# Expert loop of the MoE: selection built one batch ahead on the vector engine, and the gathered-token handshake split in two

A Trainium2 kernel in raw Bass, reviewed for correctness before it was run.

## The reference

~~~python
import jax, jax.numpy as jnp
from jax import lax
import numpy as np
D_MODEL = 1024
BATCH = 1
SEQ = 256
DEPTH = 1
HEAD_DIM = 64
NSA_HEADS = D_MODEL // 128
NSA_KV_HEADS = 2
NSA_GROUP = NSA_HEADS // NSA_KV_HEADS
CMP_LEN = 32
CMP_STRIDE = 16
CMP_HIDDEN = 4 * HEAD_DIM
SLC_BLOCK = 64
SLC_TOPN = 16
WINDOW = 512
Q_BLOCK = 128
NSA_BRANCHES = 3
POOL_WINDOWS = (2, 4, 8, 16)
POOL_WIDTH = D_MODEL // 4
POOL_GROUP_DIM = POOL_WIDTH // 4
CONV_WIDTH = D_MODEL // 4
CONV_K = 3
N_BRANCHES = 3
NSA_Q_DIM = NSA_HEADS * HEAD_DIM
NSA_KV_DIM = 6 * NSA_KV_HEADS * HEAD_DIM
NSA_GATE_DIM = NSA_HEADS * NSA_BRANCHES
MERGE_GATE_DIM = N_BRANCHES * D_MODEL
IN_SIZES = (NSA_Q_DIM, NSA_KV_DIM, NSA_GATE_DIM, POOL_WIDTH, CONV_WIDTH, CONV_WIDTH, CONV_WIDTH, MERGE_GATE_DIM)
IN_DIM = NSA_Q_DIM + NSA_KV_DIM + NSA_GATE_DIM + POOL_WIDTH + 3 * CONV_WIDTH + MERGE_GATE_DIM
N_EXPERT_GROUPS = 4
EXPERTS_PER_GROUP = 8
N_EXPERTS = N_EXPERT_GROUPS * EXPERTS_PER_GROUP
EXPERT_TOP_K = 2
D_EXPERT = D_MODEL // 4
RMS_EPS = 1e-6
NEG_INF = -1e30
FORCE_SCORE = 1e30
kernel_name = 'nsa_pool_conv_hier_moe_hybrid'
def rms_norm(x, g):
    xf = x.astype(jnp.float32)
    y = xf * lax.rsqrt(jnp.mean(xf * xf, axis=-1, keepdims=True) + RMS_EPS)
    return (y * g.astype(jnp.float32)).astype(x.dtype)
def alibi_slopes(n_heads):
    return jnp.exp2(-8.0 * jnp.arange(1, n_heads + 1, dtype=jnp.float32) / n_heads)
def masked_softmax(s, mask):
    s = jnp.where(mask, s, NEG_INF)
    return jnp.where(mask, jax.nn.softmax(s, axis=-1), 0.0)
def compress_tokens(k, pe, w1, w2):
    B, T, G, Dh = k.shape
    n_sub = CMP_LEN // CMP_STRIDE
    n_cmp = T // CMP_STRIDE - n_sub + 1
    chunks = k.reshape(B, T // CMP_STRIDE, CMP_STRIDE, G, Dh)
    blocks = jnp.concatenate([chunks[:, i:i + n_cmp] for i in range(n_sub)], axis=2)
    blocks = blocks + pe[None, None, :, None, :]
    flat = blocks.transpose(0, 1, 3, 2, 4).reshape(B, n_cmp, G, CMP_LEN * Dh)
    return jax.nn.gelu(flat @ w1) @ w2
def nsa_mixer(q, kv, gate_logits, cmp_pe, cmp_w1, cmp_w2):
    B, T, _ = q.shape
    G, R, Dh = NSA_KV_HEADS, NSA_GROUP, HEAD_DIM
    q = q.reshape(B, T, G, R, Dh)
    kv = kv.reshape(B, T, 6, G, Dh)
    k_cmp = compress_tokens(kv[:, :, 0], cmp_pe[0], cmp_w1[0], cmp_w2[0])
    v_cmp = compress_tokens(kv[:, :, 1], cmp_pe[1], cmp_w1[1], cmp_w2[1])
    n_cmp = k_cmp.shape[1]
    cmp_end = (jnp.arange(n_cmp) * CMP_STRIDE + CMP_LEN - 1).astype(jnp.float32)
    n_slc = T // SLC_BLOCK
    n_sel = min(SLC_TOPN, n_slc)
    ratio = SLC_BLOCK // CMP_STRIDE
    lead = CMP_LEN // CMP_STRIDE - 1
    to_blocks = lambda a: a.reshape(B, n_slc, SLC_BLOCK, G, Dh).transpose(0, 3, 1, 2, 4)
    k_slc, v_slc = to_blocks(kv[:, :, 2]), to_blocks(kv[:, :, 3])
    pad = ((0, 0), (WINDOW, 0), (0, 0), (0, 0))
    k_win, v_win = jnp.pad(kv[:, :, 4], pad), jnp.pad(kv[:, :, 5], pad)
    gates = jax.nn.sigmoid(gate_logits).reshape(B, T, G, R, NSA_BRANCHES)
    slopes = alibi_slopes(NSA_HEADS).reshape(G, R)
    scale = HEAD_DIM ** -0.5
    b_ix = jnp.arange(B)[:, None, None, None]
    g_ix = jnp.arange(G)[None, :, None, None]
    blk_ids = jnp.arange(n_slc)
    n_qb = T // Q_BLOCK
    def block(args):
        qb, qq, gg = args
        t = qb * Q_BLOCK + jnp.arange(Q_BLOCK)
        tf = t.astype(jnp.float32)
        d_c = tf[:, None] - cmp_end[None, :]
        s = jnp.einsum('bqgrd,bcgd->bgrqc', qq, k_cmp).astype(jnp.float32) * scale - slopes[:, :, None, None] * d_c
        p_c = masked_softmax(s, d_c >= 0)
        o_c = jnp.einsum('bgrqc,bcgd->bqgrd', p_c.astype(v_cmp.dtype), v_cmp)
        imp = jnp.pad(p_c.sum(axis=2), ((0, 0), (0, 0), (0, 0), (lead, ratio * n_slc - n_cmp)))
        imp = sum(imp[..., o:o + ratio * n_slc:ratio] for o in range(ratio + lead))
        cur = t // SLC_BLOCK
        valid = blk_ids[None, :] <= cur[:, None]
        forced = (blk_ids[None, :] == 0) | (blk_ids[None, :] == cur[:, None]) | (blk_ids[None, :] == cur[:, None] - 1)
        score = jnp.where(forced, FORCE_SCORE, jnp.where(valid, imp, NEG_INF))
        _, idx = lax.top_k(score, n_sel)
        kb = k_slc[b_ix, g_ix, idx].reshape(B, G, Q_BLOCK, n_sel * SLC_BLOCK, Dh)
        vb = v_slc[b_ix, g_ix, idx].reshape(B, G, Q_BLOCK, n_sel * SLC_BLOCK, Dh)
        pos = (idx[..., None] * SLC_BLOCK + jnp.arange(SLC_BLOCK)).reshape(B, G, Q_BLOCK, n_sel * SLC_BLOCK)
        d_s = (t[:, None] - pos).astype(jnp.float32)
        s = jnp.einsum('bqgrd,bgqkd->bgrqk', qq, kb).astype(jnp.float32) * scale - slopes[None, :, :, None, None] * d_s[:, :, None]
        p_s = masked_softmax(s, (d_s >= 0)[:, :, None])
        o_s = jnp.einsum('bgrqk,bgqkd->bqgrd', p_s.astype(vb.dtype), vb)
        start = qb * Q_BLOCK
        kw = lax.dynamic_slice_in_dim(k_win, start, WINDOW + Q_BLOCK, axis=1)
        vw = lax.dynamic_slice_in_dim(v_win, start, WINDOW + Q_BLOCK, axis=1)
        pos_w = start - WINDOW + jnp.arange(WINDOW + Q_BLOCK)
        d_w = t[:, None] - pos_w[None, :]
        m_w = (pos_w[None, :] >= 0) & (d_w >= 0) & (d_w < WINDOW)
        s = jnp.einsum('bqgrd,bkgd->bgrqk', qq, kw).astype(jnp.float32) * scale - slopes[:, :, None, None] * d_w.astype(jnp.float32)
        p_w = masked_softmax(s, m_w)
        o_w = jnp.einsum('bgrqk,bkgd->bqgrd', p_w.astype(vw.dtype), vw)
        o = gg[..., 0:1] * o_c + gg[..., 1:2] * o_s + gg[..., 2:3] * o_w
        return o.reshape(B, Q_BLOCK, NSA_HEADS * Dh)
    qs = jnp.moveaxis(q.reshape(B, n_qb, Q_BLOCK, G, R, Dh), 1, 0)
    gs = jnp.moveaxis(gates.reshape(B, n_qb, Q_BLOCK, G, R, NSA_BRANCHES), 1, 0)
    out = lax.map(block, (jnp.arange(n_qb), qs, gs))
    return jnp.moveaxis(out, 0, 1).reshape(B, T, NSA_HEADS * Dh)
def pool_mixer(u, w_grp, scale):
    B, T, _ = u.shape
    ug = u.reshape(B, T, len(POOL_WINDOWS), POOL_GROUP_DIM).astype(jnp.float32)
    cs = jnp.pad(jnp.cumsum(ug, axis=1), ((0, 0), (1, 0), (0, 0), (0, 0)))
    t = jnp.arange(T)
    outs = []
    for g, w in enumerate(POOL_WINDOWS):
        lo = jnp.maximum(t + 1 - w, 0)
        cg = cs[:, :, g]
        cnt = (t + 1 - lo).astype(jnp.float32)
        outs.append((cg[:, 1:] - cg[:, lo]) / cnt[None, :, None] - ug[:, :, g])
    pooled = jnp.stack(outs, axis=2).astype(u.dtype)
    mixed = jnp.einsum('btgc,gcd->btgd', pooled, w_grp)
    return mixed.reshape(B, T, POOL_WIDTH) * scale
def short_conv_mixer(h, b_gate, c_gate, conv_w):
    z = c_gate * h
    y = lax.conv_general_dilated(z, conv_w[:, None, :], window_strides=(1,), padding=[(CONV_K - 1, 0)],
                                 dimension_numbers=('NWC', 'WIO', 'NWC'), feature_group_count=z.shape[-1])
    return b_gate * y
def hier_moe(x, wg, bg, we, be, w1, w3, w2):
    B, T, D = x.shape
    n_tok = B * T
    xt = x.reshape(n_tok, D)
    tok = jnp.arange(n_tok)
    g_logits = (xt @ wg + bg).astype(jnp.float32)
    g_prob = jax.nn.softmax(g_logits, axis=-1)
    g_sel = jnp.argmax(g_logits, axis=-1)
    e_logits = (xt @ we + be).astype(jnp.float32).reshape(n_tok, N_EXPERT_GROUPS, EXPERTS_PER_GROUP)
    e_in = e_logits[tok, g_sel]
    top_v, top_i = lax.top_k(e_in, EXPERT_TOP_K)
    top_w = jax.nn.softmax(top_v, axis=-1) * g_prob[tok, g_sel][:, None]
    expert_id = g_sel[:, None] * EXPERTS_PER_GROUP + top_i
    combine = jnp.einsum('nk,nke->ne', top_w, jax.nn.one_hot(expert_id, N_EXPERTS, dtype=jnp.float32)).astype(x.dtype)
    out = jnp.zeros_like(xt)
    for e in range(N_EXPERTS):
        h = jax.nn.silu(xt @ w1[e]) * (xt @ w3[e])
        out = out + combine[:, e:e + 1] * (h @ w2[e])
    return out.reshape(B, T, D)
def setup_inputs(seed: int = 0) -> dict:
    key = jax.random.key(seed)
    ks = jax.random.split(key, 24)
    nrm = lambda k, shape, s: jax.random.normal(k, shape, jnp.float32) * s
    L, D = DEPTH, D_MODEL
    return {
        'x': nrm(ks[0], (BATCH, SEQ, D), 1.0),
        'norm1_g': 1.0 + nrm(ks[1], (L, D), 0.02),
        'w_in': nrm(ks[2], (L, D, IN_DIM), D ** -0.5),
        'cmp_pe': nrm(ks[3], (L, 2, CMP_LEN, HEAD_DIM), 0.1),
        'cmp_w1': nrm(ks[4], (L, 2, CMP_LEN * HEAD_DIM, CMP_HIDDEN), (CMP_LEN * HEAD_DIM) ** -0.5),
        'cmp_w2': nrm(ks[5], (L, 2, CMP_HIDDEN, HEAD_DIM), CMP_HIDDEN ** -0.5),
        'w_nsa_proj': nrm(ks[6], (L, NSA_Q_DIM, D), NSA_Q_DIM ** -0.5),
        'pool_w': nrm(ks[7], (L, len(POOL_WINDOWS), POOL_GROUP_DIM, POOL_GROUP_DIM), POOL_GROUP_DIM ** -0.5),
        'pool_scale': 1.0 + nrm(ks[8], (L, POOL_WIDTH), 0.02),
        'w_pool_proj': nrm(ks[9], (L, POOL_WIDTH, D), POOL_WIDTH ** -0.5),
        'conv_w': nrm(ks[10], (L, CONV_K, CONV_WIDTH), CONV_K ** -0.5),
        'w_conv_proj': nrm(ks[11], (L, CONV_WIDTH, D), CONV_WIDTH ** -0.5),
        'w_o': nrm(ks[12], (L, D, D), D ** -0.5),
        'norm2_g': 1.0 + nrm(ks[13], (L, D), 0.02),
        'router_group_w': nrm(ks[14], (L, D, N_EXPERT_GROUPS), D ** -0.5),
        'router_group_b': nrm(ks[15], (L, N_EXPERT_GROUPS), 0.01),
        'router_expert_w': nrm(ks[16], (L, D, N_EXPERTS), D ** -0.5),
        'router_expert_b': nrm(ks[17], (L, N_EXPERTS), 0.01),
        'expert_w1': nrm(ks[18], (L, N_EXPERTS, D, D_EXPERT), D ** -0.5),
        'expert_w3': nrm(ks[19], (L, N_EXPERTS, D, D_EXPERT), D ** -0.5),
        'expert_w2': nrm(ks[20], (L, N_EXPERTS, D_EXPERT, D), D_EXPERT ** -0.5),
        'final_norm_g': 1.0 + nrm(ks[21], (D,), 0.02),
    }
def reference(x, norm1_g, w_in, cmp_pe, cmp_w1, cmp_w2, w_nsa_proj, pool_w, pool_scale, w_pool_proj,
              conv_w, w_conv_proj, w_o, norm2_g, router_group_w, router_group_b, router_expert_w,
              router_expert_b, expert_w1, expert_w3, expert_w2, final_norm_g):
    B, T, D = x.shape
    split_at = np.cumsum(IN_SIZES)[:-1].tolist()
    h = x
    for l in range(DEPTH):
        xn = rms_norm(h, norm1_g[l])
        proj = xn @ w_in[l]
        q, kv, nsa_g, pool_u, conv_h, conv_b, conv_c, merge_g = jnp.split(proj, split_at, axis=-1)
        y_nsa = nsa_mixer(q, kv, nsa_g, cmp_pe[l], cmp_w1[l], cmp_w2[l]) @ w_nsa_proj[l]
        y_pool = pool_mixer(pool_u, pool_w[l], pool_scale[l]) @ w_pool_proj[l]
        y_conv = short_conv_mixer(conv_h, conv_b, conv_c, conv_w[l]) @ w_conv_proj[l]
        mg = jax.nn.sigmoid(merge_g).reshape(B, T, N_BRANCHES, D)
        merged = mg[:, :, 0] * y_nsa + mg[:, :, 1] * y_pool + mg[:, :, 2] * y_conv
        h = h + merged @ w_o[l]
        h = h + hier_moe(rms_norm(h, norm2_g[l]), router_group_w[l], router_group_b[l],
                         router_expert_w[l], router_expert_b[l], expert_w1[l], expert_w3[l], expert_w2[l])
    return rms_norm(h, final_norm_g)
_drawn_inputs = setup_inputs
def setup_inputs(seed=0):
    import zlib
    import numpy as np
    out = dict(_drawn_inputs(seed))
    spreads = {}
    factors = {'pool_scale': 4.603,
     'router_group_b': 48.552,
     'router_expert_b': 28.335,
     'final_norm_g': 7.575,
     'cmp_pe': 5.253,
     'norm2_g': 3.387}
    for name, (base, spread) in spreads.items():
        noise = np.random.default_rng([zlib.crc32(name.encode()), seed]).standard_normal(out[name].shape)
        drawn = base * np.exp(spread * noise) if base else spread * noise
        out[name] = __import__('jax').numpy.asarray(drawn.astype(out[name].dtype))
    for name, factor in factors.items():
        out[name] = (out[name] * factor).astype(out[name].dtype)
    return out
~~~

## The kernel before

This version passed the check below.

Parts that the change does not touch are left out, as marked.

~~~python
from contextlib import ExitStack
import concourse.bass as bass
from concourse import mybir
ALU = mybir.AluOpType
ACT = mybir.ActivationFunctionType
AX = mybir.AxisListType
F32 = mybir.dt.float32
F32R = mybir.dt.float32r
I32 = mybir.dt.int32
P = 128
D = 1024
T = 256
NT = T // P
KT = D // P
HD = 64
HEADS = 8
KVG = 2
REP = HEADS // KVG
CMP_LEN, CMP_STRIDE = 32, 16
NCMP = T // CMP_STRIDE - CMP_LEN // CMP_STRIDE + 1
POOL_WINDOWS = (2, 4, 8, 16)
PAD = 16
CONV_K = 3
GROUPS, PER_GROUP = 4, 8
NE = GROUPS * PER_GROUP
HID = D // 4
HT = HID // P
CAP = 32
EB = P // CAP
NB = NE // EB
EPS = 1e-6
NEG = -1e30
SLOT = 2048
SLOTS = 16
GATES = HEADS * 3
GELU_C = 0.7978845608028654
(CH_Q, CH_KV, CH_VG, CH_CK, CH_UH, CH_CV, CH_BC, CH_MG) = range(8)
N_MG = 4
CH_M0A = CH_MG + N_MG
CH_M0B = CH_M0A + 1
CH_NSA = CH_M0B + 1
CH_WO = CH_NSA + 1
N_CHUNKS = CH_WO + 2
VGC = 2 * P + GATES
PROJ = 2 * 2 * 2 * P
SPLITS = [n for n in range(N_CHUNKS) if n not in (CH_CK, CH_CV)]
SLOT_PROJ = 3
SET_C, SET_B, SET_A = 4, 8, 12
CHUNK_SET = {CH_Q: SET_A, CH_KV: SET_B, CH_VG: SET_C, CH_UH: SET_A, CH_BC: SET_C,
# ... lines 50 to 54 left out
NQ = NQ1 + NQ2
ROUND = 4
ECHUNK = EB * 2 * HID
MAXPASS = T // CAP
PR_G1 = 0
PR_PS = PR_G1 + KT
PR_CW = PR_PS + 2
PR_PE = PR_CW + 2 * CONV_K
PR_G2 = PR_PE + CMP_LEN
PR_N = PR_G2 + KT
K_ID = 0
K_DIST = K_ID + P
K_CB = K_DIST + 3 * P
K_CM = K_CB + NT * HEADS * 16
K_IC = K_CM + NT * 16
K_TRI = K_IC + 2 * T
K_ONE = K_TRI + P
K_IOTA = K_ONE + P
K_SL = K_IOTA + CAP
K_RK = K_SL + HEADS
K_FOLD = K_RK + PER_GROUP
K_CAP = K_FOLD + 32
K_FOLD2 = K_CAP + MAXPASS
K_N = K_FOLD2 + GROUPS + NE
def build(nc, x, params, consts, front, projs, small, wgrp, vecs, routerw, routerb, experts, out):
    with ExitStack() as ctx:
        start = {}
        def sb(name, shape, dt=F32):
            start[name] = (nc.sbuf_base + 31) // 32 * 32
            return ctx.enter_context(nc.sbuf_tensor(name, shape, dt))
        def over(name, shape, base, at=0):
            return nc.alloc_sbuf_tensor_at(name, shape, F32, offset=start[base] + 4 * at)
        def sem(name):
            return ctx.enter_context(nc.semaphore(name))
        bank = [ctx.enter_context(nc.psum_tensor(f"bank{i}", [P, 512], F32)) for i in range(8)]
# ... lines 90 to 130 left out
        PL = PAD + T
# ... lines 132 to 184 left out
        ones = con[:, K_ONE:K_ONE + P]
        iota = con[:, K_IOTA:K_IOTA + CAP]
        cbias = con[:, K_CB:K_CB + NT * HEADS * 16].rearrange("p (a c) -> p a c", c=16)
        cmask = con[:, K_CM:K_CM + NT * 16].rearrange("p (t c) -> p t c", c=16)
# ... lines 189 to 275 left out
        o_done = sem("o_done")
        ohi_done = sem("ohi_done")
        oT_done = sem("oT_done")
        m0_full = sem("m0_full")
        yn_full = sem("yn_full")
        m0_done = sem("m0_done")
        merged_done = sem("merged_done")
        mhi_done = sem("mhi_done")
        mlo_done = sem("mlo_done")
        wo_used = sem("wo_used")
        wo_full = sem("wo_full")
        h_done = sem("h_done")
        xn2_done = sem("xn2_done")
        xn2T_full = sem("xn2T_full")
        xn2T_done = sem("xn2T_done")
        lgT_full = sem("lgT_full")
        lgT_done = sem("lgT_done")
        logit_full = sem("logit_full")
        sub_done = sem("sub_done")
        exp_done = sem("exp_done")
        mask_done = sem("mask_done")
        rank_full = sem("rank_full")
        count_full = sem("count_full")
        sel_done = sem("sel_done")
        cmb_full = sem("cmb_full")
        cmb_done = sem("cmb_done")
        xg_full = sem("xg_full")
        xg_done = sem("xg_done")
        hid1_full = sem("hid1_full")
        silu_done = sem("silu_done")
        y_full = sem("y_full")
        yn_done = sem("yn_done")
        gained = sem("gained")
        dve_fin = sem("dve_fin")
        act_fin = sem("act_fin")
        comb_done = sem("comb_done")
        comb_in = sem("comb_in")
        comb_ready = sem("comb_ready")
        add_done = sem("add_done")
        hT_full = sem("hT_full")
        hT_done = sem("hT_done")
        hn_done = sem("hn_done")
        rank_done = sem("rank_done")
        sel_step = sem("sel_step")
        def one(row):
            return rt[:, row, :, 0:1]
        def wide(ap, n):
            return ap.to_broadcast([P, NT, n])
        def flat(ap):
            n = len(ap.shape) - 1
            names = ["a", "b", "c", "d"][:n]
            return ap.rearrange(f"p {' '.join(names)} -> p ({' '.join(names)})") if n > 1 else ap
        def slot(n, half):
            return (CH_CK, CH_CV).index(n) * 2 + half if n in (CH_CK, CH_CV) else CHUNK_SET[n] + 2 * half
        def raw(n, half):
# ... lines 331 to 343 left out
        def have_high(act, n, half, more=0):
            landed(act, n, half, more)
            c = floats(n)
            nc.scalar.copy(high(n, half)[:, 0:c].bitcast(F32R), raw(n, half)[:, 0:c]).then_inc(hi_done, 1)
        def have_low(dve, n, half, more=0):
            c = floats(n)
# ... lines 350 to 353 left out
        def _(sp):
# ... lines 355 to 408 left out
            rounds = experts.rearrange("(r b) q p c -> r b q p c", b=ROUND)
            with sp.Fori(1, passes * (NB // ROUND)) as r:
                for c in range(ROUND * NQ):
                    b, q = c // NQ, c % NQ
                    sp.wait_ge(expert_used, r * (ROUND * NQ) + (c - SLOTS + 1))
                    sp.dma_start(ring[:, c % SLOTS],
                                 rounds[bass.ds(r % (NB // ROUND), 1), b, q].rearrange("o p c -> (o p) c")).then_inc(expert_in[c % SLOTS], 16)
            for t in range(NT):
                sp.wait_ge((dve_fin, act_fin)[t], 1)
# ... lines 418 to 420 left out
        def _(pool):
# ... lines 422 to 457 left out
            for t in range(NT):
                nc.gpsimd.tensor_tensor(comb[:, t].rearrange("p (g e) -> p g e", g=GROUPS),
                                        rt[:, 3, t, 0:GROUPS].unsqueeze(2).to_broadcast([P, GROUPS, PER_GROUP]),
                                        rt[:, 10, t].unsqueeze(1).to_broadcast([P, GROUPS, PER_GROUP]), ALU.mult).then_inc(comb_ready, 1)
            pool.wait_ge(spare_in, 16 * sum(len(pieces) for pieces in spare))
            for n, pieces in enumerate(spare):
# ... lines 464 to 472 left out
        def _(act):
# ... lines 474 to 479 left out
            for t in range(NT):
                act.wait_ge(x_in[t], 16)
                nc.scalar.activation(squares[:, t * D:(t + 1) * D], h[:, t], ACT.Square,
                                     scale=D ** -0.5, accum_out=stat[:, t:t + 1]).then_inc(ssq_done, 1)
            act.dma_start(flat(cw2[:]), small).then_inc(small_in, 16)
            act.dma_start(flat(wg[:]), wgrp).then_inc(small_in, 16)
            act.dma_start(flat(rw[:]), routerw).then_inc(small_in, 16)
            act.dma_start(rb[:], routerb.to_broadcast([P, GROUPS + NE])).then_inc(small_in, 16)
            have_high(act, CH_Q, 0)
            act.wait_ge(prm_in, 16)
# ... lines 490 to 496 left out
            for half in range(2):
                have_high(act, CH_VG, half)
                act.wait_ge(q_full, half + 1)
                nc.scalar.mul(flat(qT[:, 2 * half:2 * half + 2]), bank[4 + half][:], HD ** -0.5).then_inc(q_done, 1)
            have_high(act, CH_UH, 0)
            act.wait_ge(kk_full, 1)
            nc.scalar.copy(flat(kT), bank[1][:]).then_inc(kk_done, 1)
            have_high(act, CH_UH, 1)
            act.wait_ge(vg_full, 1)
            for t in range(NT):
                nc.scalar.copy(vN[:, :, t], bank[2 + t][:, 0:2 * P].rearrange("p (b c) -> p b c", b=2))
                ins = nc.scalar.activation(gts[:, t], bank[2 + t][:, 2 * P:VGC], ACT.Tanh, scale=0.5)
            ins.then_inc(vg_done, 1)
            have_high(act, CH_BC, 0)
            for a in range(2):
                if a:
                    have_high(act, CH_BC, 1)
                    act.wait_ge(h_full, 1)
                    nc.scalar.copy(flat(convh), bank[1][:]).then_inc(ch_done, 1)
                act.wait_ge(hidp_full, 2 * a + 2)
                nc.scalar.copy(hidp[:, a], bank[6 + a][:, 0:2 * P]).then_inc(hidp_done, 1)
            have_high(act, CH_MG, 0)
            have_high(act, CH_MG, 1)
            with act.Fori(0, N_MG // 2) as i2:
                for s in range(2):
                    i = i2 * 2 + s
                    act.wait_ge(s_full, i * 4 + 1)
                    act.wait_ge(q_done, 2)
                    nc.scalar.copy(qcur[:], qT[:, bass.ds(i, 1)].rearrange("p r t -> p (r t)")).then_inc(qcur_done, 1)
                    have_high(act, CH_MG + 1 + s, 0, i2)
                    act.wait_ge(proj_in[s], i2 * 16 + 16)
                    act.wait_ge(b_full, 1)
                    nc.scalar.copy(projhi[:, s].bitcast(F32R), proj(s)).then_inc(projhi_done, 1)
                    def exps(u):
                        act.wait_ge(s_max, i * 4 + (u + 1) + 1)
# ... lines 532 to 537 left out
                    def take_pT(u):
                        act.wait_ge(pT_full, i * 4 + (u + 1) + 1)
                        act.wait_ge(pv_full, i * 2 + u // 2 + 1)
                        nc.scalar.copy(sPT[:, u % 2], bank[6][:, 0:3 * P]).then_inc(pT_done, 1)
                    exps(0)
                    exps(1)
# ... lines 544 to 567 left out
            act.wait_ge(scT_full, 1)
            nc.scalar.copy(scT[:, 0:T], bank[5][:, 0:T])
            nc.scalar.copy(scT[:, T:2 * T], bank[7][:, 0:T]).then_inc(scT_done, 1)
            have_high(act, CH_NSA, 1)
            gate_tanh(2)
# ... lines 573 to 575 left out
            act.wait_ge(pcT_full, 1)
            nc.scalar.copy(flat(pcT), bank[7][:]).then_inc(pcT_done, 1)
            have_high(act, CH_WO, 1)
            gate_tanh(3)
            for n in range(2):
                act.wait_ge(o_done, n + 1)
                nc.scalar.activation(flat(ohi[:, 2 * n:2 * n + 2]).bitcast(F32R), flat(oT[:, 2 * n:2 * n + 2]), ACT.Copy,
                                     scale=0.5).then_inc(ohi_done, 1)
            act.wait_ge(oT_done, 2)
            act.dma_start(g2b, vecs[0:1].to_broadcast([P, D])).then_inc(vec_in, 16)
            def merged_high(n):
                act.wait_ge(merged_done, n + 1)
                act.wait_ge(oc_full, 2)
                nc.scalar.copy(flat(mhi[n // 2][:, 2 * (n % 2):2 * (n % 2) + 2]).bitcast(F32R),
                               flat(merged[:, 2 * n:2 * n + 2])).then_inc(mhi_done, 1)
            for n in range(4):
                merged_high(n)
            have_high(act, CH_WO + 1, 0)
            have_high(act, CH_WO + 1, 1)
            for n in range(4):
                t, half = n % 2, n // 2
                act.wait_ge(h_done, n + 1)
                nc.scalar.activation(gates[n], h[:, t, half * 512:(half + 1) * 512], ACT.Square,
                                     scale=D ** -0.5, accum_out=stat[:, 4 + n:5 + n]).then_inc(ssq_done, 1)
            for k in (0, 1, 4, 5):
                act.wait_ge(xn2T_full, k // 2 + 1)
                nc.scalar.activation(xn2T[:, k], bank[4 + k // 2][:, (k % 2) * T:(k % 2 + 1) * T], ACT.Copy,
                                     scale=prm[:, PR_G2 + k:PR_G2 + k + 1]).then_inc(xn2T_done, 1)
            act.wait_ge(lgT_full, 1)
            nc.scalar.copy(lgT, bank[0][:, 0:T]).then_inc(lgT_done, 1)
            act.wait_ge(xn2_done, NT)
            act.dma_start(g2b, vecs[1:2].to_broadcast([P, D])).then_inc(vec_in, 16)
            act.wait_ge(sub_done, 1)
            nc.scalar.activation(rt[:, 1, :, 0:GROUPS], rt[:, 0, :, 0:GROUPS], ACT.Exp).then_inc(exp_done, 1)
            act.wait_ge(sub_done, 2)
            nc.scalar.activation(rt[:, 9, :, 0:1], rt[:, 8, :, 0:1], ACT.Exp).then_inc(exp_done, 1)
            act.wait_ge(passes_done, 1)
            passes = act.value_load(npass[0:1, 0:1], min_val=1, max_val=MAXPASS)
            with act.Fori(0, passes * NB) as b:
                act.wait_ge(xg_full, b * 2 + 2)
                nc.scalar.copy(flat(xgT[:, 0:4]), bank[2][:]).then_inc(xg_done, 1)
                act.wait_ge(hid1_full, b + 1)
                nc.scalar.activation(sl1, bank[0][:, 0:HID], ACT.Silu).then_inc(silu_done, 1)
                act.wait_ge(hT_full, b + 1)
                nc.scalar.copy(flat(hT), bank[1][:, 0:HT * P]).then_inc(hT_done, 1)
                for half in range(2):
                    act.wait_ge(y_full, b * 2 + (half + 1))
                    nc.scalar.copy(yN[:, half * 512:(half + 1) * 512], bank[4 + half][:]).then_inc(yn_done, 1)
            for n in range(4):
                t, half = n % 2, n // 2
                act.wait_ge(add_done, passes * (4 * NB) + n)
                nc.scalar.activation(squares[:, n * 512:(n + 1) * 512], h[:, t, half * 512:(half + 1) * 512], ACT.Square,
                                     scale=D ** -0.5, accum_out=stat[:, 12 + n:13 + n]).then_inc(ssq_done, 1)
            act.wait_ge(rstd_done, 3)
            act.wait_ge(gained, 1)
            nc.scalar.activation(fin[:, 1], fin[:, 1], ACT.Copy, scale=stat[:, 31:32]).then_inc(act_fin, 1)
        @block.vector
        def _(dve):
            for s1 in (s_max, weighed, merge_done, o_read, hn_done):
                dve.sem_inc(s1, 1)
            dve.sem_inc(add_done, 3)
            counted = [0]
            def step(ins):
                counted[0] += 1
                ins.then_inc(dve_step, 1)
                dve.wait_ge(dve_step, counted[0])
            dve.wait_ge(rstd_done, 1)
            dve.wait_ge(ident_in, 16)
# ... lines 644 to 665 left out
            for a in range(2):
                for g in range(KVG):
                    src = shf[:, a, g, 0:CMP_STRIDE * (NCMP + 1)].rearrange("p (c j z) -> p j c z", j=CMP_STRIDE // 2, z=2)
                    for hi in range(2):
                        ins = nc.vector.tensor_tensor(
                            fpe[:, a, 8 * hi:8 * hi + 8, g * NCMP:(g + 1) * NCMP],
                            src[:, :, hi:hi + NCMP, 0],
                            prm[:, PR_PE + 16 * a + 8 * hi:PR_PE + 16 * a + 8 * hi + 8].unsqueeze(2).to_broadcast([P, 8, NCMP]),
                            ALU.add)
            ins.then_inc(flat_done, 1)
# ... lines 676 to 700 left out
            for tap in range(CONV_K):
# ... lines 702 to 708 left out
                step(ins)
            nc.vector.scalar_tensor_tensor(flat(convT), flat(convT), 0.5, bank[2][:], ALU.mult, ALU.mult).then_inc(conv_done, 1)
            dve.wait_ge(mix_full, 1)
            for a in range(2):
# ... lines 713 to 718 left out
            LS = 13
            with dve.Fori(0, N_MG // 2) as i2:
                k = [0]
                def lstep(ins):
# ... lines 723 to 725 left out
                for s in range(2):
                    i = i2 * 2 + s
                    def scores(u):
                        g = u % 2
                        dve.wait_ge(s_full, i * 4 + (u + 1) + 1)
                        dve.wait_ge(p_done, i * 4 + max(u - 1, 0) + 1)
                        lstep(nc.vector.scalar_tensor_tensor(sS[:, u % 2], dist, con[:, bass.ds(i + (K_SL + g * REP), 1)],
                                                             bank[4 + u % 2][:, 0:3 * P], ALU.mult, ALU.add))
                        nc.vector.tensor_reduce(smx[:, u % 2, 0:1], sS[:, u % 2, 0:P], AX.X, ALU.max, negate=True)
                        nc.vector.tensor_reduce(smx[:, u % 2, 1:2], sS[:, u % 2, P:3 * P], AX.X, ALU.max,
                                                negate=True).then_inc(s_max, 1)
                    def weigh(u):
                        g, b = u % 2, u // 2
                        dve.wait_ge(p_done, i * 4 + (u + 1) + 1)
                        lstep(nc.vector.reciprocal(coef[:, u], ssum[:, u]))
                        gv = gts[:].rearrange("p t (a c) -> p a c t", c=3)[:, bass.ds(i + g * REP, 1), 1 + b]
                        lstep(nc.vector.tensor_tensor(coef[:, u], coef[:, u], gv.rearrange("p a t -> p (a t)"), ALU.mult))
                        nc.vector.tensor_scalar(sP[:, u % 2, 0:P], sP[:, u % 2, 0:P], coef[:, u, 0:1], None, ALU.mult)
# ... lines 744 to 765 left out
                    dve.wait_ge(pv_full, i * 2 + 3)
                    nc.vector.tensor_copy(oT[:, bass.ds(i, 1)].rearrange("p r t -> p (r t)"), bank[7][:, 0:T]).then_inc(o_read, 1)
                    assert k[0] == LS * (s + 1)
            step(nc.vector.tensor_tensor(hidu[:], hidg[:], hidg[:], ALU.mult))
# ... lines 770 to 791 left out
            step(nc.vector.tensor_reduce(pcs[:, 0], pcx, AX.X, ALU.max))
            nc.vector.tensor_tensor(pcx, pcx, pcs[:, 0].unsqueeze(2).to_broadcast([P, NT * HEADS, 16]),
                                    ALU.subtract).then_inc(csub_done, 1)
            dve.wait_ge(cexp_done, 1)
            step(nc.vector.tensor_reduce(pcs[:, 1], pcx, AX.X, ALU.add))
            step(nc.vector.reciprocal(pcs[:, 2], pcs[:, 1]))
            step(nc.vector.tensor_tensor(pcs[:, 3].rearrange("p (t a) -> p t a", t=NT), pcs[:, 2].rearrange("p (t a) -> p t a", t=NT),
                                         gts[:].rearrange("p t (a c) -> p t a c", c=3)[:, :, :, 0], ALU.mult))
            step(nc.vector.tensor_tensor(pcx, pcx, pcs[:, 3].unsqueeze(2).to_broadcast([P, NT * HEADS, 16]), ALU.mult))
            for t in range(NT):
                a = slice(t * HEADS, (t + 1) * HEADS)
                ins = nc.vector.tensor_tensor(pc[:, a, 0:16], pcx[:, a], cmask[:, t].unsqueeze(1).to_broadcast([P, HEADS, 16]), ALU.mult)
            ins.then_inc(pc_done, 1)
            have_low(dve, CH_NSA, 1)
            have_low(dve, CH_WO, 0)
            dve.wait_ge(o_read, N_MG + 1)
            for n in range(2):
                dve.wait_ge(oc_full, n + 1)
                o = flat(oT[:, 2 * n:2 * n + 2])
                nc.vector.tensor_tensor(o, o, bank[4 + n][:], ALU.add).then_inc(o_done, 1)
            for n in range(2):
                dve.wait_ge(ohi_done, n + 1)
                nc.vector.scalar_tensor_tensor(flat(olo[:, 2 * n:2 * n + 2]).bitcast(F32R), flat(oT[:, 2 * n:2 * n + 2]), 0.5,
                                               flat(ohi[:, 2 * n:2 * n + 2]), ALU.mult, ALU.subtract).then_inc(oT_done, 1)
            have_low(dve, CH_WO, 1)
            def merge(n):
                dve.wait_ge(m0_done, n + 1)
                dve.wait_ge(yn_full, n + 1)
                step(nc.vector.scalar_tensor_tensor(gates[n], gates[n], 1.0, bank[(4, 5, 0, 1)[n]][:], ALU.add, ALU.mult))
                m = flat(merged[:, 2 * n:2 * n + 2])
                nc.vector.tensor_tensor(m, m, gates[n], ALU.add).then_inc(merged_done, 1)
            def merged_low(n):
                m = flat(merged[:, 2 * n:2 * n + 2])
                dve.wait_ge(mhi_done, n + 1)
                nc.vector.tensor_tensor(flat(mlo[:, 2 * n:2 * n + 2]).bitcast(F32R), m, flat(mhi[n // 2][:, 2 * (n % 2):2 * (n % 2) + 2]),
                                        ALU.subtract).then_inc(mlo_done, 1)
            for n in range(4):
# ... lines 829 to 834 left out
            for n in range(4):
                t, half = n % 2, n // 2
                dve.wait_ge(wo_full, n + 1)
                hv = h[:, t, half * 512:(half + 1) * 512]
                nc.vector.tensor_tensor(hv, hv, bank[(2, 3, 6, 7)[n]][:], ALU.add).then_inc(h_done, 1)
            dve.wait_ge(rstd_done, 2)
            for t in range(NT):
# ... lines 842 to 852 left out
            step(nc.vector.tensor_tensor(lg, bank[3][:, 0:NT * (GROUPS + NE)].rearrange("p (t e) -> p t e", t=NT),
                                         rb[:].unsqueeze(1).to_broadcast([P, NT, GROUPS + NE]), ALU.add))
            G = lg[:, :, 0:GROUPS]
            E4 = lg[:, :, GROUPS:].rearrange("p t (g e) -> p t g e", g=GROUPS)
            step(nc.vector.tensor_reduce(one(2), G, AX.X, ALU.max))
            nc.vector.tensor_tensor(rt[:, 0, :, 0:GROUPS], G, wide(one(2), GROUPS), ALU.subtract).then_inc(sub_done, 1)
            def first_largest(out_row, vals, top, n, scratch):
                v = rt[:, scratch, :, 0:n]
                step(nc.vector.tensor_tensor(v, vals, wide(top, n), ALU.is_equal))
                step(nc.vector.tensor_tensor(v, v, rk8[:, 0:n].unsqueeze(1).to_broadcast([P, NT, n]), ALU.mult))
                step(nc.vector.tensor_reduce(one(scratch + 1), v, AX.X, ALU.max))
                step(nc.vector.tensor_tensor(rt[:, out_row, :, 0:n], v, wide(one(scratch + 1), n), ALU.is_equal))
            first_largest(3, G, one(2), GROUPS, 4)
            et = etmp.rearrange("p t (g e) -> p t g e", g=GROUPS)
            for t in range(NT):
                ins = nc.vector.tensor_tensor(et[:, t], E4[:, t], rt[:, 3, t, 0:GROUPS].unsqueeze(2).to_broadcast([P, GROUPS, PER_GROUP]), ALU.mult)
            step(ins)
            step(nc.vector.tensor_reduce(rt[:, 6], etmp.rearrange("p t (g e) -> p t e g", g=GROUPS), AX.X, ALU.add))
            step(nc.vector.tensor_reduce(one(7), rt[:, 6], AX.X, ALU.max))
            first_largest(10, rt[:, 6], one(7), PER_GROUP, 4)
            step(nc.vector.scalar_tensor_tensor(rt[:, 11], rt[:, 10], NEG, rt[:, 6], ALU.mult, ALU.add))
            step(nc.vector.tensor_reduce(one(12), rt[:, 11], AX.X, ALU.max))
            first_largest(13, rt[:, 11], one(12), PER_GROUP, 4)
            nc.vector.tensor_tensor(one(8), one(12), one(7), ALU.subtract).then_inc(sub_done, 1)
            step(nc.vector.tensor_tensor(rt[:, 14], rt[:, 10], rt[:, 13], ALU.add))
            for t in range(NT):
                ins = nc.vector.tensor_tensor(mask[:, t].rearrange("p (g e) -> p g e", g=GROUPS),
                                              rt[:, 3, t, 0:GROUPS].unsqueeze(2).to_broadcast([P, GROUPS, PER_GROUP]),
                                              rt[:, 14, t].unsqueeze(1).to_broadcast([P, GROUPS, PER_GROUP]), ALU.mult)
            ins.then_inc(mask_done, 1)
            dve.wait_ge(exp_done, 1)
            step(nc.vector.tensor_reduce(one(4), rt[:, 1, :, 0:GROUPS], AX.X, ALU.add))
            dve.wait_ge(exp_done, 2)
            step(nc.vector.tensor_scalar(one(5), one(9), 1.0, None, ALU.add))
            step(nc.vector.tensor_tensor(one(4), one(4), one(5), ALU.mult))
            nc.vector.reciprocal(one(5), one(4)).then_inc(comb_in, 1)
            dve.wait_ge(count_full, 1)
            step(nc.vector.tensor_reduce(pcnt[:, 0:1], bank[2][:, 0:NE], AX.X, ALU.max))
            step(nc.vector.tensor_scalar(pcnt[:, 8:8 + MAXPASS], steps_of_cap, pcnt[:, 0:1], None, ALU.is_lt))
            step(nc.vector.tensor_reduce(pcnt[:, 1:2], pcnt[:, 8:8 + MAXPASS], AX.X, ALU.add))
            nc.vector.tensor_copy(npass[:], pcnt[:, 1:2]).then_inc(passes_done, 1)
            dve.wait_ge(rank_full, 1)
            step(nc.vector.scalar_tensor_tensor(rank, bank[1][:, 0:NT * NE].rearrange("p (t e) -> p t e", t=NT), 1.0, mask, ALU.add, ALU.mult))
            dve.wait_ge(passes_done, 1)
            passes = dve.value_load(npass[0:1, 0:1], min_val=1, max_val=MAXPASS)
            with dve.Fori(0, passes) as rnd:
                with dve.Fori(0, NB) as bb:
                    b = rnd * NB + bb
                    dve.wait_ge(xg_full, b * 2 + 1)
                    for t in range(NT):
                        ins = nc.vector.tensor_tensor(sel[:, t], iota.unsqueeze(1).to_broadcast([P, EB, CAP]),
                                                      rank[:, t, bass.ds(bb * EB, EB)].unsqueeze(2).to_broadcast([P, EB, CAP]),
                                                      ALU.is_equal)
                    ins.then_inc(sel_step, 1)
                    dve.wait_ge(sel_step, b + 1)
                    dve.wait_ge(comb_ready, NT)
                    for t in range(NT):
                        ins = nc.vector.tensor_tensor(selw[:, t], sel[:, t],
                                                      comb[:, t, bass.ds(bb * EB, EB)].unsqueeze(2).to_broadcast([P, EB, CAP]),
                                                      ALU.mult)
                    ins.then_inc(sel_done, 1)
                    dve.wait_ge(xg_full, b * 2 + 2 + 1)
                    nc.vector.tensor_copy(flat(xgT[:, 4:8]), bank[3][:]).then_inc(xg_done, 1)
                    dve.wait_ge(cmb_full, b + 1)
                    nc.vector.tensor_copy(cmbT, bank[1][:, 0:T]).then_inc(cmb_done, 1)
                    dve.wait_ge(silu_done, b + 1)
                    nc.vector.tensor_tensor(hN, sl1, bank[0][:, HID:2 * HID], ALU.mult).then_inc(hn_done, 1)
                    for half in range(2):
                        for t in range(NT):
                            dve.wait_ge(comb_done, b * 4 + (2 * half + t + 1))
                            hv = h[:, t, half * 512:(half + 1) * 512]
                            nc.vector.tensor_tensor(hv, hv, bank[6 + t][:], ALU.add).then_inc(add_done, 1)
                nc.vector.tensor_scalar(rank, rank, float(CAP), None, ALU.subtract).then_inc(rank_done, 1)
                dve.wait_ge(rank_done, rnd + 1)
            dve.wait_ge(vec_in, 32)
            dve.wait_ge(add_done, passes * (4 * NB) + 3)
            nc.vector.tensor_tensor(fin[:, 1], h[:, 1], g2b, ALU.mult).then_inc(gained, 1)
            dve.wait_ge(rstd_done, 3)
            nc.vector.scalar_tensor_tensor(fin[:, 0], h[:, 0], stat[:, 30:31], g2b, ALU.mult, ALU.mult).then_inc(dve_fin, 1)
        @block.tensor
        def _(pe):
            mm = nc.tensor.matmul
            for s1 in (s_full, pT_full, pv_full, xg_full):
                pe.sem_inc(s1, 1)
            def turned(banks, full):
                for k in range(KT):
                    for t in range(NT):
                        ins = mm(bank[banks + k // 2][:, (k % 2) * T + t * P:(k % 2) * T + (t + 1) * P], h[:, t, k * P:(k + 1) * P],
                                 diag[:, t], start=True, stop=True)
                    if k % 2:
                        ins.then_inc(full, 1)
            pe.wait_ge(diag_done, NT)
            turned(0, xT_full)
            def product(dst, whi, wlo, ahi, alo, start, stop):
                mm(dst, whi, ahi, start=start, stop=False)
                mm(dst, whi, alo, start=False, stop=False)
                return mm(dst, wlo, ahi, start=False, stop=stop)
            def parts(n, half, c):
                return [w[:, 0:floats(n)].bitcast(F32R).rearrange("p (k c) -> p k c", c=c) for w in (high(n, half), low(n, half))]
            def split(n, half, more=0):
                pe.wait_ge(split_done, more * 4 + 2 * SPLITS.index(n) + half + 1)
            XH, XL = xhi[:].bitcast(F32R), xlo[:].bitcast(F32R)
# ... lines 955 to 1018 left out
            pe.wait_ge(ch_done, 1)
            with pe.Fori(0, N_MG // 2) as i2:
                for s in range(2):
                    i = i2 * 2 + s
# ... lines 1023 to 1175 left out
                ins = mm(bank[2][:, 0:NE], ones, mask[:, t], start=(t == 0), stop=(t == NT - 1))
            ins.then_inc(count_full, 1)
            mm(bank[1][:, 0:NE], tri, mask[:, 0], start=True, stop=True)
            mm(bank[1][:, NE:2 * NE], tri, mask[:, 1], start=True, stop=False)
            mm(bank[1][:, NE:2 * NE], ones, mask[:, 0], start=False, stop=True).then_inc(rank_full, 1)
            pe.wait_ge(passes_done, 1)
            passes = pe.value_load(npass[0:1, 0:1], min_val=1, max_val=MAXPASS)
            def expert(j, q, e):
                return ring[:, (j * NQ + q) % SLOTS, e * 512:(e + 1) * 512]
            def have_expert(j, q):
                c = j * NQ + q
                pe.wait_ge(expert_in[c % SLOTS], bb * (16 * ROUND * NQ // SLOTS) + 16 * (c // SLOTS + 1))
            with pe.Fori(0, passes * (NB // ROUND)) as bb:
                for j in range(ROUND):
                    b = bb * ROUND + j
                    pe.wait_ge(sel_step, b + 1)
                    for half in range(2):
                        for k in range(4):
                            for t in range(NT):
                                ins = mm(bank[2 + half][:, k * P:(k + 1) * P], xn2[:, t, (4 * half + k) * P:(4 * half + k + 1) * P],
                                         flat(sel[:, t]), start=(t == 0), stop=(t == NT - 1))
                        ins.then_inc(xg_full, 1)
                    pe.wait_ge(sel_done, b + 1)
                    pe.wait_ge(hT_done, b + 1)
                    for t in range(NT):
                        ins = nc.tensor.transpose(bank[1][:, t * P:(t + 1) * P], flat(selw[:, t]), ident)
                    ins.then_inc(cmb_full, 1)
                    pe.wait_ge(xg_done, b * 2 + 2)
                    pe.wait_ge(hn_done, b + 1)
                    for q in range(NQ1):
                        have_expert(j, q)
                        for e in range(EB):
                            ins = mm(bank[0][CAP * e:CAP * (e + 1)], xgT[:, q, CAP * e:CAP * (e + 1)],
                                     expert(j, q, e), start=(q == 0), stop=(q == NQ1 - 1))
                        if q == NQ1 - 1:
                            ins.then_inc(hid1_full, 1)
                        else:
                            ins.then_inc(expert_used, 1)
                    pe.wait_ge(hn_done, b + 2)
                    pe.wait_ge(cmb_done, b + 1)
                    pe.sem_inc(expert_used, 1)
                    for k in range(HT):
                        ins = nc.tensor.transpose(bank[1][:, k * P:(k + 1) * P], hN[:, k * P:(k + 1) * P], ident)
                    ins.then_inc(hT_full, 1)
                    pe.wait_ge(hT_done, b + 2)
                    def second(half, ht):
                        q = NQ1 + HT * half + ht
                        if ht == 0:
                            pe.wait_ge(yn_done, b * 2 + half + 1)
                        have_expert(j, q)
                        for e in range(EB):
                            ins = mm(bank[4 + half][CAP * e:CAP * (e + 1)], hT[:, ht, CAP * e:CAP * (e + 1)],
                                     expert(j, q, e), start=(ht == 0), stop=(ht == HT - 1))
                        return ins
                    def combine(half):
                        pe.wait_ge(yn_done, b * 2 + (half + 1) + 1)
                        for t in range(NT):
                            pe.wait_ge(add_done, b * 4 + max(2 * half + t - 1, 0) + 3)
                            mm(bank[6 + t][:], cmbT[:, t * P:(t + 1) * P], yN[:, half * 512:(half + 1) * 512],
                               start=True, stop=True).then_inc(comb_done, 1)
                    second(0, 0).then_inc(expert_used, 1)
                    second(0, 1).then_inc(y_full, 1)
# ... lines 1238 to 1242 left out
def constants():
    import numpy as np
    c = np.zeros((P, K_N), np.float32)
    q = np.arange(P)[:, None]
# ... lines 1247 to 1253 left out
    c[:, K_ONE:K_ONE + P] = 1.0
    c[:, K_IOTA:K_IOTA + CAP] = np.arange(1, CAP + 1)
    slopes = 2.0 ** (-8.0 * np.arange(1, HEADS + 1) / HEADS)
    for t in range(NT):
# ... lines 1258 to 1269 left out
    c[:, K_FOLD2:K_N] = q % HD == np.arange(GROUPS + NE)[None, :]
    c[:, K_CAP:K_CAP + MAXPASS] = CAP * np.arange(MAXPASS)
    c[:, K_RK:K_RK + PER_GROUP] = PER_GROUP - np.arange(PER_GROUP)
    return c
def kernel(**inputs):
    import numpy as np
    import concourse.bacc as bacc
    from concourse.bass_utils import run_bass_kernel_spmd as run
    a = {k: np.asarray(v) for k, v in inputs.items()}
    def tiles(w):
# ... lines 1280 to 1313 left out
    for g in range(4):
        o = (g % 2) * HD
        wgrp[o:o + HD, g // 2, o:o + HD] = a["pool_w"][0, g]
    w1 = a["expert_w1"][0].reshape(NB, EB, NQ1, P, HID)
    w3 = a["expert_w3"][0].reshape(NB, EB, NQ1, P, HID)
    w2 = a["expert_w2"][0].reshape(NB, EB, HT, P, 2, 512)
    experts = np.concatenate([
        np.concatenate([w1, w3], axis=4).transpose(0, 2, 3, 1, 4).reshape(NB, NQ1, P, ECHUNK),
        w2.transpose(0, 4, 2, 3, 1, 5).reshape(NB, NQ2, P, ECHUNK)], axis=1)
    arrays = {
        "x": a["x"][0],
# ... lines 1325 to 1327 left out
        "projs": projs,
        "small": tiles(a["cmp_w2"][0].reshape(2 * HID, HD)),
        "wgrp": wgrp.reshape(P, 2 * P),
        "vecs": np.stack([a["norm2_g"][0], a["final_norm_g"]]),
# ... lines 1332 to 1338 left out
    for name, v in arrays.items():
        feed[f"in_{name}"] = np.ascontiguousarray(v)
        args.append(nc.dram_tensor(f"in_{name}", v.shape, F32, kind="ExternalInput").ap())
    args.append(nc.dram_tensor("out_y", (T, D), F32, kind="ExternalOutput").ap())
# ... lines 1343 to 1346 left out
~~~

## The change

The vector engine should build the one-hot selection (`sel`, `selw`) for batch b+1 before it waits on the expert arithmetic of batch b, so that the tensor engine can start the next gather without waiting for the final adds. The batch body becomes three helpers, `select`, `gathered` and `through`. The first selection is hoisted ahead of the loops, and the last batch of each pass is peeled so that `rank` drops by `CAP` before the next pass's first selection. The shared `xg_done` semaphore becomes `xg0_done` and `xg1_done`, so the first four contraction steps need only ScalarE's half of `xgT`.

~~~diff
--- before.py
+++ after.py
@@ -299,9 +299,10 @@
         sel_done = sem("sel_done")
         cmb_full = sem("cmb_full")
         cmb_done = sem("cmb_done")
         xg_full = sem("xg_full")
-        xg_done = sem("xg_done")
+        xg0_done = sem("xg0_done")
+        xg1_done = sem("xg1_done")
         hid1_full = sem("hid1_full")
         silu_done = sem("silu_done")
         y_full = sem("y_full")
         yn_done = sem("yn_done")
@@ -612,9 +613,9 @@
             act.wait_ge(passes_done, 1)
             passes = act.value_load(npass[0:1, 0:1], min_val=1, max_val=MAXPASS)
             with act.Fori(0, passes * NB) as b:
                 act.wait_ge(xg_full, b * 2 + 2)
-                nc.scalar.copy(flat(xgT[:, 0:4]), bank[2][:]).then_inc(xg_done, 1)
+                nc.scalar.copy(flat(xgT[:, 0:4]), bank[2][:]).then_inc(xg0_done, 1)
                 act.wait_ge(hid1_full, b + 1)
                 nc.scalar.activation(sl1, bank[0][:, 0:HID], ACT.Silu).then_inc(silu_done, 1)
                 act.wait_ge(hT_full, b + 1)
                 nc.scalar.copy(flat(hT), bank[1][:, 0:HT * P]).then_inc(hT_done, 1)
@@ -892,39 +893,49 @@
             step(nc.vector.tensor_reduce(pcnt[:, 1:2], pcnt[:, 8:8 + MAXPASS], AX.X, ALU.add))
             nc.vector.tensor_copy(npass[:], pcnt[:, 1:2]).then_inc(passes_done, 1)
             dve.wait_ge(rank_full, 1)
             step(nc.vector.scalar_tensor_tensor(rank, bank[1][:, 0:NT * NE].rearrange("p (t e) -> p t e", t=NT), 1.0, mask, ALU.add, ALU.mult))
+            def select(b, bb):
+                for t in range(NT):
+                    ins = nc.vector.tensor_tensor(sel[:, t], iota.unsqueeze(1).to_broadcast([P, EB, CAP]),
+                                                  rank[:, t, bass.ds(bb * EB, EB)].unsqueeze(2).to_broadcast([P, EB, CAP]),
+                                                  ALU.is_equal)
+                ins.then_inc(sel_step, 1)
+                dve.wait_ge(sel_step, b + 1)
+                dve.wait_ge(comb_ready, NT)
+                for t in range(NT):
+                    ins = nc.vector.tensor_tensor(selw[:, t], sel[:, t],
+                                                  comb[:, t, bass.ds(bb * EB, EB)].unsqueeze(2).to_broadcast([P, EB, CAP]),
+                                                  ALU.mult)
+                ins.then_inc(sel_done, 1)
+            def gathered(b):
+                dve.wait_ge(xg_full, b * 2 + 2 + 1)
+                nc.vector.tensor_copy(flat(xgT[:, 4:8]), bank[3][:]).then_inc(xg1_done, 1)
+                dve.wait_ge(cmb_full, b + 1)
+                nc.vector.tensor_copy(cmbT, bank[1][:, 0:T]).then_inc(cmb_done, 1)
+            def through(b):
+                dve.wait_ge(silu_done, b + 1)
+                nc.vector.tensor_tensor(hN, sl1, bank[0][:, HID:2 * HID], ALU.mult).then_inc(hn_done, 1)
+                for half in range(2):
+                    for t in range(NT):
+                        dve.wait_ge(comb_done, b * 4 + (2 * half + t + 1))
+                        hv = h[:, t, half * 512:(half + 1) * 512]
+                        nc.vector.tensor_tensor(hv, hv, bank[6 + t][:], ALU.add).then_inc(add_done, 1)
+            select(0, 0)
             dve.wait_ge(passes_done, 1)
             passes = dve.value_load(npass[0:1, 0:1], min_val=1, max_val=MAXPASS)
             with dve.Fori(0, passes) as rnd:
-                with dve.Fori(0, NB) as bb:
+                with dve.Fori(0, NB - 1) as bb:
                     b = rnd * NB + bb
-                    dve.wait_ge(xg_full, b * 2 + 1)
-                    for t in range(NT):
-                        ins = nc.vector.tensor_tensor(sel[:, t], iota.unsqueeze(1).to_broadcast([P, EB, CAP]),
-                                                      rank[:, t, bass.ds(bb * EB, EB)].unsqueeze(2).to_broadcast([P, EB, CAP]),
-                                                      ALU.is_equal)
-                    ins.then_inc(sel_step, 1)
-                    dve.wait_ge(sel_step, b + 1)
-                    dve.wait_ge(comb_ready, NT)
-                    for t in range(NT):
-                        ins = nc.vector.tensor_tensor(selw[:, t], sel[:, t],
-                                                      comb[:, t, bass.ds(bb * EB, EB)].unsqueeze(2).to_broadcast([P, EB, CAP]),
-                                                      ALU.mult)
-                    ins.then_inc(sel_done, 1)
-                    dve.wait_ge(xg_full, b * 2 + 2 + 1)
-                    nc.vector.tensor_copy(flat(xgT[:, 4:8]), bank[3][:]).then_inc(xg_done, 1)
-                    dve.wait_ge(cmb_full, b + 1)
-                    nc.vector.tensor_copy(cmbT, bank[1][:, 0:T]).then_inc(cmb_done, 1)
-                    dve.wait_ge(silu_done, b + 1)
-                    nc.vector.tensor_tensor(hN, sl1, bank[0][:, HID:2 * HID], ALU.mult).then_inc(hn_done, 1)
-                    for half in range(2):
-                        for t in range(NT):
-                            dve.wait_ge(comb_done, b * 4 + (2 * half + t + 1))
-                            hv = h[:, t, half * 512:(half + 1) * 512]
-                            nc.vector.tensor_tensor(hv, hv, bank[6 + t][:], ALU.add).then_inc(add_done, 1)
+                    gathered(b)
+                    select(b + 1, bb + 1)
+                    through(b)
+                b = rnd * NB + (NB - 1)
+                gathered(b)
                 nc.vector.tensor_scalar(rank, rank, float(CAP), None, ALU.subtract).then_inc(rank_done, 1)
                 dve.wait_ge(rank_done, rnd + 1)
+                select(b + 1, 0)
+                through(b)
             dve.wait_ge(vec_in, 32)
             dve.wait_ge(add_done, passes * (4 * NB) + 3)
             nc.vector.tensor_tensor(fin[:, 1], h[:, 1], g2b, ALU.mult).then_inc(gained, 1)
             dve.wait_ge(rstd_done, 3)
@@ -1199,11 +1210,12 @@
                     pe.wait_ge(hT_done, b + 1)
                     for t in range(NT):
                         ins = nc.tensor.transpose(bank[1][:, t * P:(t + 1) * P], flat(selw[:, t]), ident)
                     ins.then_inc(cmb_full, 1)
-                    pe.wait_ge(xg_done, b * 2 + 2)
                     pe.wait_ge(hn_done, b + 1)
                     for q in range(NQ1):
+                        if q % 4 == 0:
+                            pe.wait_ge((xg0_done, xg1_done)[q // 4], b + 1)
                         have_expert(j, q)
                         for e in range(EB):
                             ins = mm(bank[0][CAP * e:CAP * (e + 1)], xgT[:, q, CAP * e:CAP * (e + 1)],
                                      expert(j, q, e), start=(q == 0), stop=(q == NQ1 - 1))
~~~

## The check

The check is the build for the chip, then a run in the instruction-level simulator with its race detector on. The run must end, and the outputs must be finite and agree with the reference within bounds. The ways it can end:

A. it passes
B. a data race: two accesses to the same memory (SBUF, PSUM or DRAM) that nothing orders, a PSUM bank conflict among them
C. a semaphore race: a wait that different increments can meet, or an increment or clear that is not ordered with a wait and can change what the wait sees
D. deadlock or hang: instructions wait on each other for ever, whether the build finds the cycle, the simulator stops, or the run times out
E. NaN or inf turns up in an output or on the way
F. wrong values: finite, but they differ from the reference by more than the check allows
G. a read of memory that was never written or still holds another tile's data, or an access out of bounds
H. the build refuses the kernel: no space, an operand or instruction that the hardware rules do not allow, or a check of the builder such as low-precision accumulation
I. the chip stops the program with an error

## The review, before the run

The main risk is overwriting `sel` and `selw` a batch early.

**`sel`.** The gather matmuls of batch b read it. `select(b + 1, ...)` runs after `gathered(b)`, which waits `xg_full, b * 2 + 2 + 1`. The tensor engine starts `xg_full` at 1 and adds one per half, so 2b+3 is reached only when both halves of gather b are done. The dropped wait `xg_full, b * 2 + 1` is therefore covered. For batch 0 it was already met by the initial increment.

**`selw`.** The transposes of batch b read it. `gathered(b)` waits `cmb_full, b + 1` before the next `select`.

**Counts.** `select(0, 0)` brings `sel_step` and `sel_done` to 1, and `select(b + 1, ...)` brings them to b+2. The self-wait is `(b+1)+1`, which matches. PE waits b+1 on each, and these increments all come from VectorE in program order. Each pass makes seven selects in the loop and one in the tail, so the total is 8·passes+1. The surplus one has no consumer, and no wait needs an exact value.

**`rank`.** The selects for bb = 0..7 of a pass all precede the subtraction. Each waits on `sel_step`, so its reads of `rank` have finished. The subtraction is followed by `rank_done, rnd + 1` before `select(b + 1, 0)`. The VectorE page of the Trainium skill says program order alone does not make such a read safe, and the wait is there. The largest start is (6+1)·4 = 28, and 28+4 = 32 = `NE`, so the slice stays in bounds.

**`xgT` and banks 2 and 3.** `NQ1` is 8 by the reshape of `w1`, so `q % 4 == 0` hits q = 0 and 4, with indices 0 and 1. Each semaphore gets one increment per batch against `b + 1`. Both are waited within batch b, so gather b+1 cannot overwrite bank 2 or 3 before its copy. PE reading rows 0–3 while VectorE writes rows 4–7 touches disjoint bytes. Rewriting `xgT` for b+1 follows that batch's gather, which PE issues after its last read for b.

**Overlap that is new.** Gather b+1 may now run while VectorE is still adding batch b.
- Banks 6 and 7: `combine` still waits `add_done, b * 4 + ... + 3`, so no overwrite precedes the read.
- `cmbT`: `gathered(b+1)` follows `through(b)`, which waited `comb_done` up to 4b+4, so PE has finished reading it.
- Bank 1: PE waits `cmb_done` before the `hN` transposes, and `hT_done` before the next `selw` transposes.
- Bank 0 and `sl1`: `hn_done, b + 1` remains ahead of the first matmul. It implies that both the Silu read and the multiply of the previous batch are done.
- By the bank rule on the skill's PSUM page, the new concurrent accesses (PE on 0–3, VectorE on 6–7 or 3/1) fall in different banks or are ordered by these waits.

**Deadlock.** `select` waits only on itself and on `comb_ready`, whose Pool inputs come earlier. PE reaches `cmb_full` for b+1 without needing `through(b+1)`. It needs `hn_done, b + 2`, which `through(b)` supplies. `through(b)` needs PE's batch b, which needs select b, `gathered(b)`, ScalarE's copies and, step by step, only earlier parts of `through(b)` itself (the multiply, then the first adds). No cycle appears, across a pass boundary included.

**End of kernel.** The surplus selection compares with a `rank` that is at most 0, so it writes finite zeros. It precedes the last adds in VectorE order. ScalarE's final squares wait on `add_done`, so even a shared buffer would be ordered.

**Numerics.** The operations, and the order of additions into `h`, are unchanged.

**Least trusted.** The surplus `select(b + 1, 0)` and the longer life of `sel` and `selw`, because their allocations are in omitted lines. An overlap with `hN`, `sl1`, `hT` or `yN` would now matter. Nothing shown suggests one. One extra semaphore and the static `bass.ds(0, EB)` are minor build risks.

A 0.91, B 0.03, C 0.01, D 0.015, E 0.003, F 0.015, G 0.005, H 0.01, I 0.002

Forecast: A

## The result

The version passed the check.

## Why

The change moves a producer one batch ahead. It holds because a consumer's completion is waited on before each early overwrite, and each count still fits its wait.

**`sel` and `selw`.** Each is a single buffer, so `select(b + 1, bb + 1)` overwrites what the tensor engine used for batch b. Just before it, `gathered(b)` waits `xg_full, b * 2 + 2 + 1`. `xg_full` starts at 1 and gains two per batch, so 2b+3 means both gather halves of batch b have finished. The wait `cmb_full, b + 1` covers the `selw` transposes. Had `select` stood before `gathered`, VectorE would have written `sel` while the gather matmuls could still read it: a data race. The removed wait `xg_full, b * 2 + 1` guarded the previous batch, and `gathered` of that batch now covers it.

**The split semaphore.** ScalarE and VectorE both incremented `xg_done`, and a wait for 2b+2 needed both. To enter the product after one half, the change gives each half a name. A wait for 2b+1 on the shared counter could have been met by either engine, so the tensor engine might have read rows 0–3 of `xgT` before ScalarE's copy. With `xg0_done` and `xg1_done`, each gains one per batch and each is waited at `b + 1`, at q = 0 and q = 4.

**Banks 2 and 3.** Both halves are waited within batch b, so gather b+1, later in tensor-engine order, cannot overwrite a bank before it is copied.

**Bank 0 and `sl1`.** `hn_done` starts at 1, so the kept wait `hn_done, b + 1` means the multiply in `through(b - 1)` is finished. That multiply reads bank 0 and `sl1`.

**Banks 6 and 7.** For the first half of batch b, `combine` waits for `add_done` at 4b+3. With the initial 3, that means every add of the earlier batches. The second half waits for 4b+4 and 4b+5, which free bank 6 and then bank 7.

**`cmbT`.** `gathered(b + 1)` follows `through(b)`, whose last wait is `comb_done` at 4b+4.

**The pass edge.** The order is `gathered(b)`, the subtraction of `CAP`, `rank_done, rnd + 1`, `select(b + 1, 0)`, `through(b)`. Each earlier selection waited on its own `sel_step`, so no read of `rank` is outstanding when the subtraction writes. With the selection ahead of the subtraction, the first batch of a second pass would have gathered the first pass's tokens again. Those experts would be added twice: finite, wrong values.

**The surplus selection.** There are 8·passes+1 selections and 8·passes consumers. The last one is never read, and `select` waits on no consumer of its own batch. It cannot hang.

**Not settled.** `passes` is data-dependent and its value in the run is not shown. If it was 1, the order at the pass edge affected only the unread surplus selection, and its correctness across passes rests on the trace above. The allocations of `sel` and `selw` are in omitted lines, so their freedom from harmful overlap rests on the passed check: an unordered overlap would show as a race, an ordered one that does harm as wrong values or as a read of memory that holds another tile's data. No trip or slip was tried separately (not run).

## On a chip

The PSUM page of the Trainium skill says that the chip does not stall when two engines touch one bank and quadrant at once: it raises an error and can return wrong data. The waits quoted above must therefore keep the new overlaps apart under real timing as well. Whether the earlier selection saves time is not shown, since no timing is given.

## The review in hindsight

The forecast was right. The deciding step was to ask, for each early overwrite, which wait proves that the old reader has finished: "The dropped wait `xg_full, b * 2 + 1` is therefore covered", with `cmb_full, b + 1` doing the same for `selw`. It also closed the pass edge by counting selections (8·passes+1) and by placing `rank_done` between the subtraction and the next read.

Two steps were thin, though neither was wrong. The review says the surplus selection meets a `rank` "that is at most 0" without deriving it: `passes` counts the multiples of 32 below the largest expert count, so 32·passes is at least that count, which is the largest value `rank` can start from. It also rests the rewrite of `xgT` on tensor-engine order, while a semaphore chain exists: the tensor engine waits `hn_done, b + 2` in batch b, which needs `silu_done`, which needs `hid1_full` from the last matmul that reads `xgT`. The review might also have said that a run with a single pass would not test the multi-pass order.

## What to carry to other kernels

When a producer is moved one trip ahead over a single buffer, find the wait that proves the old consumer finished, and check that it stands before the new write in the producer's own order. When a shared counter is to release work after only part of its increments, and either contributor's increment could meet that wait, give each contributor its own semaphore, because the partial count then does not say who made it. At a peeled loop end, check that state updated per outer trip changes before the first early read for the next trip, with a completion wait between them; as the review noted, program order alone does not make such a read safe. Count the surplus trip and confirm that nothing needs it.
